# A change to a kernel

A Trainium2 kernel in raw Bass. Each change is traced through the code before it is run; then its result is given, and at the end why.

## The inputs

From the reference program:

~~~python
D_MODEL = 1024
BATCH = 1
SEQ = 256
DEPTH = 2
D_MIX = D_MODEL
D_MLSTM = D_MIX // 2
D_S5 = D_MIX - D_MLSTM
MLSTM_HEADS = 4
MLSTM_HEAD_DIM = D_MLSTM // MLSTM_HEADS
MLSTM_CHUNK = 64
CONV_WIDTH = 4
S5_GROUP = 16
S5_GROUPS = D_S5 // S5_GROUP
S5_STATE = 64
D_FF_DENSE = 2816
N_EXPERTS = 8
TOP_K = 2
D_FF_EXPERT = 3584
N_DENSE = (DEPTH + 1) // 2
N_MOE = DEPTH // 2
RMS_EPS = 1e-6
PROJ_SPLITS = (D_MLSTM, 2 * D_MLSTM, 3 * D_MLSTM, 4 * D_MLSTM,
               4 * D_MLSTM + MLSTM_HEADS, 4 * D_MLSTM + 2 * MLSTM_HEADS)
PROJ_COLS = 4 * D_MLSTM + 2 * MLSTM_HEADS + D_S5
kernel_name = "hybrid_mlstm_s5_moe_trunk"
~~~

The reference program's inputs, by name, type and shape:

~~~text
x: float32 [1, 256, 1024]
norm_mix: float32 [2, 1024]
w_in: float32 [2, 1024, 2568]
conv_qk: float32 [2, 4, 1024]
b_igate: float32 [2, 4]
b_fgate: float32 [2, 4]
norm_mlstm: float32 [2, 512]
s5_a_re: float32 [2, 32, 64]
s5_a_im: float32 [2, 32, 64]
s5_log_dt: float32 [2, 32]
s5_b_re: float32 [2, 32, 64, 16]
s5_b_im: float32 [2, 32, 64, 16]
s5_c_re: float32 [2, 32, 16, 64]
s5_c_im: float32 [2, 32, 16, 64]
s5_d: float32 [2, 512]
w_glu: float32 [2, 512, 512]
norm_s5: float32 [2, 512]
w_out: float32 [2, 1024, 1024]
norm_ffn: float32 [2, 1024]
ffn_w_gate: float32 [1, 1024, 2816]
ffn_w_up: float32 [1, 1024, 2816]
ffn_w_down: float32 [1, 2816, 1024]
moe_w_router: float32 [1, 1024, 8]
moe_b_router: float32 [1, 8]
moe_w_gate: float32 [1, 8, 1024, 3584]
moe_w_up: float32 [1, 8, 1024, 3584]
moe_w_down: float32 [1, 8, 3584, 1024]
norm_final: float32 [1024]
~~~

## The kernel

This version passes the check below. Parts that the changes do not touch are left out, as marked.

~~~python
from contextlib import ExitStack
import math
import numpy as np
import concourse.bass as bass
from concourse import mybir
F32 = mybir.dt.float32
F32R = mybir.dt.float32r
I32 = mybir.dt.int32
ALU = mybir.AluOpType
ACT = mybir.ActivationFunctionType
AX = mybir.AxisListType.X
P = 128
SEQ, DM = 256, 1024
NT = SEQ // P
KT = DM // P
DEPTH = 2
DH = 128
NH = 4
DML = NH * DH
DS5 = DM - DML
CW = 4
GP = 16
NS = 64
NG = DS5 // GP
CT = DS5 // P
PAIRS = NG // 2
PPC = PAIRS // CT
FD = 2816
FT = FD // P
NE = 8
FE = 3584
GW = 512
NJ = FE // GW
EPS = 1e-6
IF0 = 4 * DML
U0 = IF0 + 2 * NH
QK = 2 * DML // P
# ... lines 38 to 42 left out
SPLIT = 7
PER_ITEM = 6 * NJ
SPLITS = 2 * PER_ITEM
def item_halves():
    order = []
# ... lines 48 to 52 left out
def part_no(kind, j, z=0):
    return 2 * item_halves().index((kind, j, z // 2)) + z % 2
def ffn_parts():
    order = []
# ... lines 57 to 70 left out
GELU_A = 0.044715
GELU_B = math.sqrt(2.0 / math.pi)
VEC_ROWS = [("norm_mix", KT), ("conv", CW * QK), ("norm_mlstm", NH), ("s5_d", CT), ("norm_s5", CT), ("norm_ffn", KT)]
VEC_PER = sum(n for _, n in VEC_ROWS)
def vec_col(l, name, i=0):
    at = l * VEC_PER
    for n, rows in VEC_ROWS:
        if n == name:
            return at + i
        at += rows
# ... lines 81 to 88 stand in the diff
    def lo(name, who):
        out.append((name, who, turn["lo"] % 4))
        turn["lo"] += 1
    def hi(name, who):
        out.append((name, who, 4 + turn["hi"] % 4))
        turn["hi"] += 1
# ... lines 95 to 102 left out
    for l in range(DEPTH):
# ... lines 104 to 110 left out
        y = 0
        for i in range(PAIRS):
            for n in mixer_steps(l).get(i, []):
                out.append((n, "V" if n[0] == "if" else "A", 4 + turn["hi"] % 2))
                turn["hi"] += 1
# ... lines 116 to 141 stand in the diff
        if l == 0:
            for f in range(FT):
                lo(("gu", f), "V")
            for t in range(NT):
                for c in range(2):
                    out.append((("ffn", t, c), "V", 4 + 2 * t + c))
        else:
            out.append((("router",), "V", 4))
            out.append((("pos",), "V", 5))
    return out
# ... lines 152 to 158 stand in the diff
            n += name[0] != "y"
            self.at[name] = (n, who, count[who], bank)
            self.before[name] = last.get(bank)
            last[bank] = name
        self.last = last
# ... lines 164 to 171 left out
def trunk_kernel(nc, x, norm_mix, w_in, conv_qk, b_igate, b_fgate, norm_mlstm, s5_a_re, s5_a_im, s5_log_dt,
# ... lines 173 to 179 left out
    with ctx:
        def sb(name, shape, dt=F32):
            return ctx.enter_context(nc.sbuf_tensor(name, shape, dt))
        def sem(name):
            return ctx.enter_context(nc.semaphore(name))
        ring = sb("ring", [P, RING, CHUNK])
        arena = sb("arena", [P, 20000])
        arena_end = nc.sbuf_base
        x_res = sb("x_res", [P, NT, DM])
        hn = sb("hn", [P, NT, DM])
        hnT = sb("hnT", [P, KT, SEQ])
        hnT_end = nc.sbuf_base
        ident = sb("ident", [P, P])
        ones = sb("ones", [P, P])
# ... lines 194 to 199 stand in the diff
        vec = sb("vec", [P, DEPTH * VEC_PER])
        s5p = sb("s5p", [P, 3, DEPTH, PAIRS])
        bT = sb("bT", [P, 2, CT, P])
        cT = sb("cT", [P, 3, CT, P])
# ... lines 204 to 207 left out
        b_if = sb("b_if", [NH, DEPTH, 2])
        small = sb("small", [P, 64])
        at = [0]
        def carve(shape, base=None):
            n = int(np.prod(shape))
            a = at[0] if base is None else base
            if base is None:
                at[0] += n
            assert a + n <= 20000, (a, n)
            v = arena[:, a:a + n]
            letters = "abcd"[:len(shape)]
            if len(shape) > 1:
                v = v.rearrange(f"p ({' '.join(letters)}) -> p {' '.join(letters)}",
                                **{k: s for k, s in zip(letters[1:], shape[1:])})
            return v
# ... lines 223 to 226 left out
        qk = carve([QK, SEQ])
        v_aug = carve([NT, NH, DH + 1])
        o_gate = carve([NT, DML])
        uT = carve([CT, SEQ])
# ... lines 231 to 237 stand in the diff
        state = carve([2, SEQ])
        back = carve([2, 2, 2, SEQ])
        mix_end = at[0]
        mixT = hn[:, :, :].rearrange("p t d -> p (t d)").rearrange("p (k t) -> p k t", t=SEQ)
# ... lines 242 to 248 stand in the diff
        b_blk = carve([2, PAIRS, 2, GP], pbase)
        b_tmp = carve([4, PAIRS, GP], pbase + 4 * PAIRS * GP)
        c_dup = carve([2, CT, 2, NS], pbase + 8 * PAIRS * GP)
        vec_rows = carve([P], 0)
# ... lines 253 to 301 left out
        ffn_x_hi = sem("ffn_x_hi")
        ffn_x_lo = sem("ffn_x_lo")
        ffn_hi = sem("ffn_hi")
        ffn_lo = sem("ffn_lo")
# ... lines 306 to 312 stand in the diff
        pool_chain = sem("pool_chain")
        ms_ready = sem("ms_ready")
        rs_ready = sem("rs_ready")
        hn_ready = sem("hn_ready")
# ... lines 317 to 324 left out
        back_used = sem("back_used")
        conv_ready = sem("conv_ready")
        qk_ready = sem("qk_ready")
        g_in = sem("g_in")
        g_out = sem("g_out")
        gate_rows = sem("gate_rows")
        y_in = sem("y_in")
        y_tanh = sem("y_tanh")
        y_ready = sem("y_ready")
        glu_ready = sem("glu_ready")
        dec_ready = sem("dec_ready")
        score_ready = sem("score_ready")
        hm_ready = sem("hm_ready")
        mixed_s5 = sem("mixed_s5")
# ... lines 339 to 362 left out
        def bank(name):
            return ps[banks.at[name][3]]
        def arrived(eng, name):
            if name[0] == "y":
                eng.wait_ge(back_used, PAIRS * name[1] + PPC * (name[2] + 1))
            else:
                eng.wait_ge(product_ready, banks.at[name][0])
        def wait_drained(eng, name):
            _, who, n, _ = banks.at[name]
            eng.wait_ge(drained[who], n)
        def open_bank(eng, name):
            if banks.before[name]:
                wait_drained(eng, banks.before[name])
        def chunk(name):
            return ring[:, chunk_no[name] % RING, :]
        def chunk_wait(eng, name):
            n = chunk_no[name]
            eng.wait_ge(ring_full[n % RING], 16 * (n // RING + 1))
        def wait_unused(eng, c):
            kind, i = c[0], c[1]
            if kind in ("fg", "fu", "fd"):
                f = min((i + 1) * GW // P, FT) - 1
                eng.wait_ge(ffn_lo, f_parts.index((kind, f)) + 1)
                return
            last = {"u": ("u", i, 1), "q": ("qk", i, 1), "k": ("qk", i, 3), "v": ("v", i, 1), "o": ("o", i, 1),
# ... lines 388 to 390 left out
        def ffn_raw(n):
            kind, f = f_parts[n]
# ... lines 393 to 397 left out
        def ffn_split(n, w):
            part = w[:, n % SPLIT, :]
# ... lines 400 to 407 left out
        def part_used(eng, it, kind, j, z=3):
            eng.wait_ge(split_used, it * SPLITS + (part_no(kind, j, z) + 1))
        def v3(ap, k):
            return ap.rearrange("p (k n) -> p k n", k=k)
        block = ctx.enter_context(nc.Block())
        @block.sync
        def _(sp):
            sp.dma_start(x_res[:, :, :], x.rearrange("b (t p) d -> p (b t) d", p=P)).then_inc(s_x, 16)
            rows = {"norm_mix": norm_mix, "norm_mlstm": norm_mlstm, "s5_d": s5_d, "norm_s5": norm_s5,
                    "norm_ffn": norm_ffn}
            for l in range(DEPTH):
                for name, n in VEC_ROWS:
                    a = vec_col(l, name)
                    if name == "conv":
                        src = conv_qk[l].rearrange("w (k p) -> (w k) p", p=P)
# ... lines 423 to 506 left out
        def _(pool):
            chain = [0]
            def link(ins):
                chain[0] += 1
                ins.then_inc(pool_chain, 1)
                pool.wait_ge(pool_chain, chain[0])
# ... lines 513 to 530 left out
            def rsqrt(cols):
                nc.gpsimd.tensor_tensor(small[:, cols], small[:, cols], neg_half[:, 0:cols.stop - cols.start],
                                        ALU.pow).then_inc(rs_ready, 1)
# ... lines 534 to 552 left out
            for l in range(DEPTH):
# ... lines 554 to 558 left out
                wait_drained(pool, ("ss", l))
# ... lines 560 to 567 left out
        def _(act):
            chain = [0]
            def link(ins):
                chain[0] += 1
                ins.then_inc(act_chain, 1)
                act.wait_ge(act_chain, chain[0])
            def prep(l):
                act.wait_ge(prep_in, 3 * l + 1)
                nc.scalar.activation(fac[:, 0, :], s5p[:, 2, l, :], ACT.Exp).then_inc(fac_act, 1)
                act.wait_ge(prep_in, 3 * l + 2)
                nc.scalar.activation(fac[:, 1, :], fac[:, 4, :], ACT.Exp).then_inc(fac_act, 1)
                act.wait_ge(prep_in, 3 * l + 3)
                nc.scalar.activation(fac[:, 2, :], fac[:, 5, :], ACT.Sin).then_inc(fac_act, 1)
                nc.scalar.activation(fac[:, 3, :], fac[:, 6, :], ACT.Sin, scale=-1.0,
                                     bias=half_pi[:, 0:1]).then_inc(fac_act, 1)
                for i, n in enumerate(("b_re", "b_im")):
                    arrived(act, (n, l))
                    nc.scalar.activation(bT[:, i, :, :], v3(bank((n, l))[:, :], CT),
                                         ACT.Copy).then_inc(drained["A"], 1)
            def xT(l, what):
                for j in (1, 3):
# ... lines 589 to 593 left out
                    ins.then_inc(drained["A"], 1)
            def trig_pair(l, i2):
# ... lines 596 to 600 left out
                link(nc.scalar.activation(phase[:, 1, :, :], phase[:, 0, :, :], ACT.Abs))
                nc.scalar.activation(trig[:, b, :, 1, :], phase[:, 0, :, :], ACT.Sin, scale=SIN_SCALE)
                nc.scalar.activation(trig[:, b, :, 0, :], phase[:, 1, :, :], ACT.Sin, scale=-SIN_SCALE,
                                     bias=half_pi[:, 0:1])
# ... lines 605 to 610 stand in the diff
                    nc.scalar.activation(uT[:, 2 * i:2 * i + 2, :], v3(bank(("u", l, i))[:, :], 2),
                                         ACT.Copy).then_inc(drained["A"], 1)
                trig_pair(l, 0)
                trig_pair(l, 1)
                for i in range(PAIRS):
                    for n in mixer_steps(l).get(i, []):
                        if n[0] == "if":
                            continue
                        arrived(act, n)
                        src = bank(n)[:, :]
# ... lines 621 to 626 stand in the diff
                        else:
                            nc.scalar.activation(o_gate[:, n[2], :], src, ACT.Tanh,
                                                 scale=0.5).then_inc(drained["A"], 1)
                    if i % 2 == 1 and i // 2 + 2 < PAIRS // 2:
                        trig_pair(l, i // 2 + 2)
                    if i in (5, 7, 9, 11):
                        m = (i - 5) // 2
# ... lines 634 to 659 stand in the diff
                        c = vec_col(l, "norm_mlstm", 2 * i + k)
                        ins = nc.scalar.activation(mixT[:, 2 * i + k, :], bank(("hmT", l, i))[:, k * SEQ:(k + 1) * SEQ],
                                                   ACT.Copy, scale=vec[:, c:c + 1])
                    ins.then_inc(drained["A"], 1)
            def ffn_high(n):
                kind, f = f_parts[n]
                chunk_wait(act, (kind, f * P // GW))
# ... lines 667 to 671 left out
                nc.scalar.activation(ffn_split(n, w_hi), ffn_raw(n), ACT.Copy).then_inc(ffn_hi, 1)
            prep(0)
            for l in range(DEPTH):
# ... lines 675 to 678 left out
                if l == 0:
                    wait_drained(act, ("oh", 0, NT - 1, 1))
# ... lines 681 to 684 left out
                if l == 0:
                    for j in range(4):
                        wait_drained(act, ("xT", 0, 1, j))
                        k = slice(2 * j, 2 * j + 2)
                        nc.scalar.activation(hnT_hi[:, k, :], hnT[:, k, :], ACT.Copy).then_inc(ffn_x_hi, 1)
                    for n in range(SPLIT, len(f_parts) + SPLIT):
                        kind, f = f_parts[n - SPLIT]
# ... lines 692 to 700 left out
            nc.scalar.activation(rt[:, 8, :, 0:1], rt[:, 7, :, 0:1], ACT.Exp).then_inc(route_exp, 1)
# ... lines 702 to 706 left out
            def hidden_out(it, j):
                act.wait_ge(e_tr, it * NJ + (j + 1))
                nc.scalar.activation(hidT_hi[:, :, :], v3(ps[4][:, :], 4), ACT.Copy).then_inc(a_hT, 1)
            def y_out(it):
                part_used(act, it, "d", NJ - 1)
                nc.scalar.activation(ye[:, 0:512], ps[6][:, :], ACT.Copy)
                nc.scalar.activation(ye[:, 512:1024], ps[7][:, :], ACT.Copy).then_inc(a_ye, 1)
            def split(it, q, first):
# ... lines 715 to 718 left out
                nc.scalar.activation(w_hi[:, q % SPLIT, :], raw_part(q), ACT.Copy).then_inc(hi_ready, 1)
            def item(it, first=False):
                for q in range(SPLITS):
# ... lines 722 to 731 left out
                    if q == after_part(part_no("u", 1, 3)):
                        act.wait_ge(e_pt, it + 1)
                        nc.scalar.activation(pickT, v3(ps[5][:, 0:SEQ], NT), ACT.Copy).then_inc(a_pt, 1)
                    split(it, q, first)
            wait_drained(act, ("oh", 1, NT - 1, 1))
# ... lines 737 to 744 left out
            last = n_over + (NE - 1)
# ... lines 746 to 748 left out
        def _(dve):
            V = nc.vector
            chain = [0]
            def link(ins):
                chain[0] += 1
                ins.then_inc(dve_chain, 1)
                dve.wait_ge(dve_chain, chain[0])
# ... lines 756 to 767 left out
            def xT(l, what):
                for j in (0, 2):
# ... lines 770 to 774 left out
                    ins.then_inc(drained["V"], 1)
            def prep(l):
# ... lines 777 to 828 left out
                for i, n in enumerate(("c_re", "c_im")):
                    arrived(dve, (n, l))
                    src = bank((n, l))[:, :].rearrange("p (k g c) -> p k g c", g=2, c=GP)
# ... lines 832 to 837 left out
                    ins.then_inc(drained["V"], 1)
            def s5_tile(l, i):
# ... lines 840 to 846 left out
                ins.then_inc(drained["V"], 1)
# ... lines 848 to 853 left out
                if n >= 2:
                    dve.wait_ge(back_used, n - 1)
                V.tensor_tensor(back[:, n % 2, 0, :, :], state[:, :, :], trig[:, b, k, 0:2, :], ALU.mult)
                V.tensor_tensor(back[:, n % 2, 1, :, :], state[:, :, :], trig[:, b, k, 1:3, :],
                                ALU.mult).then_inc(tile_done, 1)
            def y_tile(l, c):
                arrived(dve, ("y", l, c))
# ... lines 861 to 867 stand in the diff
                    for k in (2 * m, 2 * m + 1):
                        col = vec_col(l, "conv", w * QK + k)
                        src = qk_pre[:, k, w:w + SEQ]
                        if w == 0:
                            ins = V.tensor_scalar(qk[:, k, :], src, vec[:, col:col + 1], None, ALU.mult)
                        else:
                            ins = V.scalar_tensor_tensor(out=qk[:, k, :], in0=src, scalar=vec[:, col:col + 1],
                                                         in1=qk[:, k, :], op0=ALU.mult, op1=ALU.add)
# ... lines 876 to 897 stand in the diff
                    arrived(dve, ("num", l, h - 2))
# ... lines 899 to 908 stand in the diff
                                       in1=dec[:, h % 2, :], op0=ALU.mult, op1=ALU.mult).then_inc(drained["V"], 1)
            def head_out(l, h):
                arrived(dve, ("num", l, h))
                num = v3(bank(("num", l, h))[:, :], 2)
                e = small[:, 32 + 2 * NH:32 + 4 * NH].rearrange("p (t h) -> p t h", t=NT)[:, :, h:h + 1]
                d = small[:, 48 + 2 * h:50 + 2 * h].unsqueeze(2)
                link(V.scalar_tensor_tensor(out=d, in0=num[:, :, DH:DH + 1], scalar=-1.0, in1=e, op0=ALU.mult,
                                            op1=ALU.max))
                link(V.scalar_tensor_tensor(out=d, in0=num[:, :, DH:DH + 1], scalar=1.0, in1=d, op0=ALU.mult,
                                            op1=ALU.max))
                link(V.reciprocal(d, d))
                for t in range(NT):
                    ins = V.tensor_scalar(hm[:, t, h, :], num[:, t, 0:DH], small[:, 48 + 2 * h + t:49 + 2 * h + t],
                                          None, ALU.mult)
                ins.then_inc(drained["V"], 1)
                wait_drained(dve, ("num", l, h))
                for t in range(NT):
                    ins = V.tensor_tensor_reduce(out=rot[:, 0, 0, t * P:(t + 1) * P], in0=hm[:, t, h, :],
                                                 in1=hm[:, t, h, :], scale=1.0, scalar=0.0, op0=ALU.mult,
                                                 op1=ALU.add, accum_out=small[:, 16 + t * NH + h:17 + t * NH + h])
                return ins
# ... lines 930 to 936 left out
            def ffn_hidden(f):
# ... lines 938 to 941 left out
                    dve.wait_ge(ffn_hid, f)
                V.tensor_tensor(f_hid, f_silu[:, f % 2, :], bank(("gu", f))[:, SEQ:2 * SEQ],
                                ALU.mult).then_inc(drained["V"], 1)
                wait_drained(dve, ("gu", f))
# ... lines 946 to 951 stand in the diff
            arrived(dve, ("vec",))
            V.tensor_copy(vec[:, :], bank(("vec",))[:, 0:DEPTH * VEC_PER]).then_inc(drained["V"], 1)
            arrived(dve, ("s5p",))
            V.tensor_copy(s5p[:, :, :, :].rearrange("p a l g -> p (a l g)"),
                          bank(("s5p",))[:, 0:3 * DEPTH * PAIRS]).then_inc(drained["V"], 1)
# ... lines 957 to 959 left out
            prep(0)
            dve.wait_ge(s_x, 16)
            for l in range(DEPTH):
                norm(4 * l + 1)
# ... lines 964 to 995 stand in the diff
                                           in0=ysT[:, 2 * i:2 * i + 2, :].rearrange("p a b -> p (a b)"), scalar=1.0,
                                           in1=gT[:, 2 * i:2 * i + 2, :].rearrange("p a b -> p (a b)"),
# ... lines 998 to 1020 stand in the diff
                        c = 16 + t * NH + h
# ... lines 1022 to 1033 stand in the diff
                        xs = x_res[:, t, 512 * c:512 * c + 512]
                        wait_drained(dve, ("os", l, t, c))
                        V.tensor_tensor(xs, bank(("oh", l, t, c))[:, :], xs, ALU.add).then_inc(drained["V"], 1)
                wait_drained(dve, ("oh", l, NT - 1, 1))
                if l == 0:
# ... lines 1039 to 1044 left out
                if l == 0:
# ... lines 1046 to 1056 left out
                    for t in range(NT):
                        for c in range(2):
                            arrived(dve, ("ffn", t, c))
                            xs = x_res[:, t, 512 * c:512 * c + 512]
                            V.tensor_tensor(xs, bank(("ffn", t, c))[:, :], xs, ALU.add).then_inc(drained["V"], 1)
# ... lines 1062 to 1072 left out
            V.tensor_tensor(R(0), bank(("router",))[:, 0:NT * NE].rearrange("p (t e) -> p t e", t=NT), row(b_rt[:, :]),
                            ALU.add).then_inc(drained["V"], 1)
# ... lines 1075 to 1194 left out
        def _(pe):
            M = nc.tensor.matmul
            def done(ins):
                ins.then_inc(product_ready, 1)
# ... lines 1199 to 1235 left out
            def mixer(l):
                have_hnT(l, 0)
                chunk_wait(pe, ("u", l))
# ... lines 1239 to 1253 left out
                for i in range(PAIRS):
                    for n in mixer_steps(l).get(i, []):
                        if n[0] == "if":
                            pe.wait_ge(s_wif, 16 * (l + 1))
                            open_bank(pe, n)
                            for m in range(2):
                                for k in range(KT):
# ... lines 1261 to 1266 stand in the diff
                            a = (n[2] % 2) * 2 * P
                            done(channels(n, v3(chunk(c), KT), (a, a + P)))
                        else:
                            chunk_wait(pe, (n[0], l))
# ... lines 1271 to 1282 left out
                        wait_drained(pe, ("c_im", l))
                    pe.wait_ge(tile_done, n + 1)
                    r = slice(32 * j, 32 * j + 32)
                    for q, (m, a, b) in enumerate(((0, 0, 0), (1, 0, 1), (2, 1, 0), (2, 1, 1))):
# ... lines 1287 to 1363 stand in the diff
                                     ident[0:DEPTH * VEC_PER, 0:DEPTH * VEC_PER]))
            pe.wait_ge(dt_wide, 1)
            done(nc.tensor.transpose(bank(("s5p",))[:, 0:96], s5_rows[0:96, :], ident[0:96, 0:96]))
            prep(0)
            for l in range(DEPTH):
# ... lines 1369 to 1375 left out
                if l == 0:
                    def down(f):
# ... lines 1378 to 1380 left out
                        hi, lo = ffn_split(n, w_hi), ffn_split(n, w_lo)
# ... lines 1382 to 1396 left out
                    for f in range(FT):
                        open_bank(pe, ("gu", f))
                        for m, c in enumerate(("fg", "fu")):
                            n = f_parts.index((c, f))
                            pe.wait_ge(ffn_lo, n + 1)
                            hi, lo = ffn_split(n, w_hi), ffn_split(n, w_lo)
# ... lines 1403 to 1439 left out
            def swiglu(it, kind, j, b):
                for z in range(4):
                    q = part_no(kind, j, z)
                    pe.wait_ge(lo_ready, it * SPLITS + (q + 1))
                    hi, lo = v3(w_hi[:, q % SPLIT, :], 2), v3(w_lo[:, q % SPLIT, :], 2)
# ... lines 1445 to 1517 left out
def kernel(**inputs):
# ... lines 1519 to 1524 left out
    for name in _INS:
        a = _np.ascontiguousarray(inputs[name])
        arrays[f"in_{name}_dram"] = a
        args.append(nc.dram_tensor(f"in_{name}_dram", a.shape, _mybir.dt.from_np(a.dtype), kind="ExternalInput").ap())
    for i, (shape, dtype) in enumerate(_OUTS):
        dt = _mybir.dt.from_np(_np.dtype(dtype))
        args.append(nc.dram_tensor(f"out_{i}_dram", shape, dt, kind="ExternalOutput").ap())
# ... lines 1532 to 1535 left out
~~~

## The check

Each version is built for the chip and then run in the instruction-level simulator with its race detector on. The run must end, and the outputs must be finite and agree with the reference within bounds. A version can fail by a data race, a semaphore race, a deadlock, NaN or inf, wrong values, a read of memory that it has not written, or a refusal by the build. The simulator fills memory that was never written with NaN and refuses most reads of bytes that still belong to an earlier tile.

## Change 1, to the kernel above

~~~diff
--- before.py
+++ after.py
@@ -81,8 +81,13 @@
     raise KeyError(name)
 def mixer_steps(l):
     proj = {0: [("if", l)], 2: [("qk", l, 0)], 4: [("qk", l, 1)], 6: [("qk", l, 2)], 8: [("qk", l, 3)],
-            10: [("v", l, 0)], 12: [("v", l, 1)], 14: [("o", l, 0)], 15: [("o", l, 1)]}
+            10: [("v", l, 0)], 11: [("tr", l)], 12: [("v", l, 1)], 14: [("o", l, 0)], 15: [("o", l, 1)]}
     return proj
+def mixer_tail(l):
+    order = [("mu", l, 0), ("mu", l, 1), ("sc", l, 0), ("sc", l, 1), ("z", l, 0), ("z", l, 1), ("num", l, 0),
+             ("mu", l, 2), ("sc", l, 2), ("num", l, 1), ("mu", l, 3), ("sc", l, 3), ("num", l, 2), ("ss", l),
+             ("os", l, 0, 0), ("num", l, 3), ("os", l, 0, 1), ("os", l, 1, 0), ("os", l, 1, 1)]
+    return order + [("hmT", l, i) for i in range(2)] + [("oh", l, t, c) for t in range(NT) for c in range(2)]
 def products():
     out = [(("vec",), "V", 0), (("s5p",), "V", 1)]
     turn = {"lo": 0, "hi": 0}
@@ -116,26 +121,11 @@
             if i + 4 < PAIRS:
                 lo(("bu", l, i + 4), "V")
             if i % PPC == PPC - 1:
-                out.append((("y", l, i // PPC), "V", 6 + y % 2))
+                out.append((("y", l, i // PPC), "Y", 6 + y % 2))
                 y += 1
-        hi(("tr", l), "A")
-        for i in range(2):
-            lo(("z", l, i), "A")
-        for h in range(NH):
-            hi(("mu", l, h), "V")
-            hi(("sc", l, h), "V")
-            if h:
-                lo(("num", l, h - 1), "V")
-        lo(("num", l, NH - 1), "V")
-        hi(("ss", l), "V")
-        for t in range(NT):
-            for c in range(2):
-                hi(("os", l, t, c), "V")
-        for i in range(2):
-            lo(("hmT", l, i), "A")
-        for t in range(NT):
-            for c in range(2):
-                lo(("oh", l, t, c), "V")
+        for n in mixer_tail(l):
+            kind = n[0]
+            (lo if kind in ("z", "num", "os") else hi)(n, "A" if kind in ("z", "ss", "hmT") else "V")
         if l == 0:
             prep(1)
         norm(l, 1)
@@ -152,7 +142,7 @@
 class Banks:
     def __init__(self):
         self.at, self.before = {}, {}
-        last, count = {}, {"V": 0, "A": 0}
+        last, count = {}, {"V": 0, "A": 0, "Y": 0}
         n = 0
         for name, who, bank in products():
             count[who] += 1
@@ -194,6 +184,7 @@
         lower = sb("lower", [P, P])
         cmask = sb("cmask", [P, SEQ])
         times = sb("times", [P, SEQ])
+        gate_max = sb("gate_max", [NH, SEQ])
         head_pick = sb("head_pick", [NH, NH, P])
         neg_half = sb("neg_half", [P, NT * NH])
         half_pi = sb("half_pi", [P, 1])
@@ -231,7 +222,6 @@
         gT = carve([CT, SEQ])
         ysT = carve([CT, SEQ])
         hm = carve([NT, NH, DH])
-        trig_at = at[0]
         trig = carve([2, 2, 3, SEQ])
         rot = carve([2, 2, SEQ])
         drive = carve([2, SEQ])
@@ -242,7 +232,8 @@
         sbase = mix_end - 2 * 2 * 2 * SEQ
         dec = carve([2, SEQ + P], sbase)
         scr = carve([2, SEQ + P], sbase + 2 * (SEQ + P))
-        gates = carve([10, SEQ], trig_at)
+        gates = hm[0:NH, :, :, :].rearrange("p a b c -> p (a b c)") \
+            .rearrange("p (r t) -> p r t", r=4)
         pbase = mix_end - 8 * SEQ - 2 * SEQ - 2 * SEQ - 4 * SEQ
         b_raw = sb("b_raw", [P, 2, PAIRS, GP])
         c_raw = sb("c_raw", [P, 2, CT, NS])
@@ -306,7 +297,7 @@
         ffn_used = sem("ffn_used")
         ffn_hid = sem("ffn_hid")
         product_ready = sem("product_ready")
-        drained = {"V": sem("drained_v"), "A": sem("drained_a")}
+        drained = {"V": sem("drained_v"), "A": sem("drained_a"), "Y": sem("drained_y")}
         consts = sem("consts")
         dve_chain = sem("dve_chain")
         act_chain = sem("act_chain")
@@ -605,6 +596,15 @@
                 ins = nc.scalar.activation(trig[:, b, :, 2, :], phase[:, 1, :, :], ACT.Sin, scale=-SIN_SCALE,
                                            bias=half_pi[:, 0:1])
                 ins.then_inc(trig_ready, 1)
+            def gelu_square(l, c):
+                wait_drained(act, ("y", l, c))
+                nc.scalar.activation(gT[:, c, :], ysT[:, c, :], ACT.Square).then_inc(y_in, 1)
+            def gelu_tanh(l, c):
+                act.wait_ge(y_tanh, CT * l + c + 1)
+                nc.scalar.activation(gT[:, c, :], gT[:, c, :], ACT.Tanh, scale=GELU_B).then_inc(y_ready, 1)
+            def dec_exp(l, h):
+                wait_drained(act, ("mu", l, h))
+                nc.scalar.activation(dec[:, h % 2, :], dec[:, h % 2, :], ACT.Exp).then_inc(dec_ready, 1)
             def mixer(l):
                 for i in range(2):
                     arrived(act, ("u", l, i))
@@ -621,6 +621,9 @@
                         if n[0] == "qk":
                             dst = qk_pre[:, 2 * n[2]:2 * n[2] + 2, CW - 1:]
                             nc.scalar.activation(dst, v3(src, 2), ACT.Copy).then_inc(drained["A"], 1)
+                        elif n[0] == "tr":
+                            nc.scalar.activation(small[:, 32:32 + 4 * NH], src[:, 0:4 * NH],
+                                                 ACT.Copy).then_inc(drained["A"], 1)
                         elif n[0] == "v":
                             nc.scalar.activation(v_aug[:, n[2], :, 0:DH], v3(src, NH),
                                                  ACT.Copy).then_inc(drained["A"], 1)
@@ -634,26 +637,30 @@
                         act.wait_ge(conv_ready, 4 * l + m + 1)
                         nc.scalar.activation(qk[:, 2 * m:2 * m + 2, :], qk[:, 2 * m:2 * m + 2, :],
                                              ACT.Silu).then_inc(qk_ready, 1)
-                for c in range(CT):
-                    wait_drained(act, ("y", l, c))
-                    nc.scalar.activation(gT[:, c, :], ysT[:, c, :], ACT.Square).then_inc(y_in, 1)
-                    act.wait_ge(y_tanh, CT * l + c + 1)
-                    nc.scalar.activation(gT[:, c, :], gT[:, c, :], ACT.Tanh, scale=GELU_B).then_inc(y_ready, 1)
-                act.wait_ge(g_in, 2 * l + 1)
-                link(nc.scalar.activation(gates[0:NH, 2, :], gates[0:NH, 1, :], ACT.Exp))
-                nc.scalar.activation(gates[0:NH, 3, :], gates[0:NH, 2, :], ACT.Ln, bias=1.0).then_inc(g_out, 1)
-                act.wait_ge(g_in, 2 * l + 2)
-                nc.scalar.activation(gates[0:NH, 8, :], gates[0:NH, 7, :], ACT.Exp).then_inc(gate_rows, 1)
-                arrived(act, ("tr", l))
-                nc.scalar.activation(small[:, 32:32 + 4 * NH], bank(("tr", l))[:, 0:4 * NH],
-                                     ACT.Copy).then_inc(drained["A"], 1)
+                    if i == 3:
+                        act.wait_ge(g_in, 2 * l + 1)
+                        link(nc.scalar.activation(gates[:, 1, :], gates[:, 1, :], ACT.Exp))
+                        nc.scalar.activation(gates[:, 1, :], gates[:, 1, :], ACT.Ln, bias=1.0).then_inc(g_out, 1)
+                    if i == 5:
+                        act.wait_ge(g_in, 2 * l + 2)
+                        nc.scalar.activation(gates[:, 0, :], gates[:, 0, :], ACT.Exp).then_inc(gate_rows, 1)
+                    if i % PPC == 1 and i > PPC:
+                        gelu_square(l, i // PPC - 1)
+                    if i % PPC == 3 and i > PPC:
+                        gelu_tanh(l, i // PPC - 1)
+                gelu_square(l, CT - 1)
+                gelu_tanh(l, CT - 1)
+                dec_exp(l, 0)
+                dec_exp(l, 1)
                 for i in range(2):
                     arrived(act, ("z", l, i))
                     nc.scalar.activation(ysT[:, 2 * i:2 * i + 2, :], v3(bank(("z", l, i))[:, :], 2), ACT.Tanh,
                                          scale=0.25).then_inc(drained["A"], 1)
-                for h in range(NH):
-                    wait_drained(act, ("mu", l, h))
-                    nc.scalar.activation(dec[:, h % 2, :], dec[:, h % 2, :], ACT.Exp).then_inc(dec_ready, 1)
+                dec_exp(l, 2)
+                arrived(act, ("ss", l))
+                nc.scalar.activation(small[:, 8:8 + NT], bank(("ss", l))[:, 0:NT], ACT.Copy, scale=1.0 / DS5,
+                                     bias=16.0 * EPS).then_inc(drained["A"], 1)
+                dec_exp(l, 3)
                 for i in range(2):
                     arrived(act, ("hmT", l, i))
                     for k in range(2):
@@ -861,7 +868,15 @@
                 col = vec_col(l, "s5_d", c)
                 V.scalar_tensor_tensor(out=ysT[:, c, :], in0=uT[:, c, :], scalar=vec[:, col:col + 1],
                                        in1=bank(("y", l, c))[:, 0:SEQ], op0=ALU.mult,
-                                       op1=ALU.add).then_inc(drained["V"], 1)
+                                       op1=ALU.add).then_inc(drained["Y"], 1)
+            def gelu_inner(l, c):
+                dve.wait_ge(y_in, CT * l + c + 1)
+                link(V.tensor_scalar(gT[:, c, :], gT[:, c, :], GELU_A, 1.0, ALU.mult, ALU.add))
+                V.tensor_tensor(gT[:, c, :], gT[:, c, :], ysT[:, c, :], ALU.mult).then_inc(y_tanh, 1)
+            def gelu_outer(l, c):
+                dve.wait_ge(y_ready, CT * l + c + 1)
+                V.scalar_tensor_tensor(out=gT[:, c, :], in0=gT[:, c, :], scalar=1.0, in1=ysT[:, c, :],
+                                       op0=ALU.add, op1=ALU.mult).then_inc(glu_ready, 1)
             def conv(l, m):
                 wait_drained(dve, ("qk", l, m))
                 for w in range(CW):
@@ -876,22 +891,28 @@
                     if w < CW - 1:
                         link(ins)
                 ins.then_inc(conv_ready, 1)
-            def gate_sums(l):
-                G = lambda i: gates[0:NH, i, :]
-                link(V.tensor_scalar(G(0), G(0), b_if[:, l, 1:2], None, ALU.add))
+            def gate_start(l):
+                G = lambda i: gates[:, i, :]
+                arrived(dve, ("if", l))
+                rows = v3(bank(("if", l))[0:NH, :], 2)
+                V.tensor_copy(G(3), rows[:, 0, :])
+                V.tensor_scalar(G(0), rows[:, 1, :], b_if[:, l, 1:2], None, ALU.add).then_inc(drained["V"], 1)
+                wait_drained(dve, ("if", l))
                 V.scalar_tensor_tensor(out=G(1), in0=G(0), scalar=-1.0, in1=G(0), op0=ALU.mult,
                                        op1=ALU.min).then_inc(g_in, 1)
+            def gate_sums(l):
+                G = lambda i: gates[:, i, :]
                 dve.wait_ge(g_out, l + 1)
-                link(V.scalar_tensor_tensor(out=G(4), in0=G(0), scalar=0.0, in1=G(3), op0=ALU.min,
+                link(V.scalar_tensor_tensor(out=G(0), in0=G(0), scalar=0.0, in1=G(1), op0=ALU.min,
                                             op1=ALU.subtract))
-                link(V.tensor_tensor_scan(G(5), ones[0:NH, 0:1].to_broadcast([NH, SEQ]), G(4), 0.0,
+                link(V.tensor_tensor_scan(G(2), ones[0:NH, 0:1].to_broadcast([NH, SEQ]), G(0), 0.0,
                                           ALU.mult, ALU.add))
-                link(V.scalar_tensor_tensor(out=G(6), in0=G(9), scalar=b_if[:, l, 0:1], in1=G(5), op0=ALU.add,
+                link(V.scalar_tensor_tensor(out=G(3), in0=G(3), scalar=b_if[:, l, 0:1], in1=G(2), op0=ALU.add,
                                             op1=ALU.subtract))
-                link(V.tensor_tensor_scan(G(2), G(6), G(6), 0.0, ALU.max, ALU.max))
-                V.scalar_tensor_tensor(out=G(7), in0=G(5), scalar=-1.0, in1=G(2), op0=ALU.mult,
+                link(V.tensor_tensor_scan(gate_max[:, :], G(3), G(3), 0.0, ALU.max, ALU.max))
+                V.scalar_tensor_tensor(out=G(0), in0=G(2), scalar=-1.0, in1=gate_max[:, :], op0=ALU.mult,
                                        op1=ALU.subtract).then_inc(g_in, 1)
-            def head(l, h):
+            def head_decay(l, h):
                 arrived(dve, ("mu", l, h))
                 mu = bank(("mu", l, h))
                 if h >= 2:
@@ -899,10 +920,12 @@
                 a0, a1 = small[:, 32 + h:33 + h], small[:, 32 + NH + h:33 + NH + h]
                 if h == 0:
                     wait_drained(dve, ("tr", l))
+                    arrived(dve, ("y", l, CT - 1))
                 V.scalar_tensor_tensor(out=dec[:, h % 2, 0:SEQ], in0=mu[:, 0:SEQ], scalar=a0, in1=cmask[:, :],
                                        op0=ALU.add, op1=ALU.min)
                 V.scalar_tensor_tensor(out=dec[:, h % 2, SEQ:], in0=mu[:, P:SEQ], scalar=a1, in1=cmask[:, 0:P],
                                        op0=ALU.add, op1=ALU.min).then_inc(drained["V"], 1)
+            def head_score(l, h):
                 arrived(dve, ("sc", l, h))
                 dve.wait_ge(dec_ready, NH * l + h + 1)
                 V.scalar_tensor_tensor(out=scr[:, h % 2, :], in0=bank(("sc", l, h))[:, 0:SEQ + P], scalar=DH ** -0.5,
@@ -946,6 +969,12 @@
                 link(V.tensor_copy(f_hid_hi[:, f % 3, :], f_hid))
                 V.tensor_tensor(f_hid_lo[:, f % 3, :], f_hid, f_hid_hi[:, f % 3, :].bitcast(F32),
                                 ALU.subtract).then_inc(ffn_hid, 1)
+            def out_s5(l, t, c):
+                arrived(dve, ("os", l, t, c))
+                dve.wait_ge(rs_ready, 4 * l + 2)
+                xs = x_res[:, t, 512 * c:512 * c + 512]
+                V.scalar_tensor_tensor(out=xs, in0=bank(("os", l, t, c))[:, :], scalar=small[:, 8 + t:9 + t],
+                                       in1=xs, op0=ALU.mult, op1=ALU.add).then_inc(drained["V"], 1)
             dve.wait_ge(s_par, 16 * (2 * len(VEC_ROWS) + 5))
             V.tensor_copy(s5_rows[64:96, :].rearrange("p (h s) -> p h s", h=2),
                           dt_rows[64:96, :].unsqueeze(2).to_broadcast([32, 2, NS])).then_inc(dt_wide, 1)
@@ -964,32 +993,32 @@
                 xT(l, 0)
                 for i in range(PAIRS):
                     s5_tile(l, i)
-                    if i % PPC == PPC - 1 and i // PPC:
-                        y_tile(l, i // PPC - 1)
+                    c = i // PPC - 1
+                    if c >= 0 and i % PPC == 1:
+                        y_tile(l, c)
+                    if c >= 0 and i % PPC == 2:
+                        gelu_inner(l, c)
+                    if c >= 0 and i % PPC == 3:
+                        gelu_outer(l, c)
                     if i == 3:
-                        arrived(dve, ("if", l))
-                        gb = bank(("if", l))
-                        V.tensor_copy(hm[0:NH, 0, :, :].rearrange("p a b -> p (a b)"),
-                                      gb[0:NH, :]).then_inc(drained["V"], 1)
+                        gate_start(l)
+                    if i == 5:
+                        gate_sums(l)
                     if i in (4, 6, 8, 10):
                         conv(l, (i - 4) // 2)
                 y_tile(l, CT - 1)
-                for c in range(CT):
-                    dve.wait_ge(y_in, CT * l + c + 1)
-                    link(V.tensor_scalar(gT[:, c, :], gT[:, c, :], GELU_A, 1.0, ALU.mult, ALU.add))
-                    V.tensor_tensor(gT[:, c, :], gT[:, c, :], ysT[:, c, :], ALU.mult).then_inc(y_tanh, 1)
-                    dve.wait_ge(y_ready, CT * l + c + 1)
-                    V.scalar_tensor_tensor(out=gT[:, c, :], in0=gT[:, c, :], scalar=1.0, in1=ysT[:, c, :],
-                                           op0=ALU.add, op1=ALU.mult).then_inc(glu_ready, 1)
-                dve.wait_ge(back_used, PAIRS * (l + 1))
-                wait_drained(dve, ("if", l))
-                kept = v3(hm[0:NH, 0, :, :].rearrange("p a b -> p (a b)"), 2)
-                V.tensor_copy(gates[0:NH, 9, :], kept[:, 0, :])
-                link(V.tensor_copy(gates[0:NH, 0, :], kept[:, 1, :]))
-                gate_sums(l)
+                head_decay(l, 0)
+                gelu_inner(l, CT - 1)
+                head_decay(l, 1)
+                gelu_outer(l, CT - 1)
+                head_score(l, 0)
+                head_score(l, 1)
                 for t in range(NT):
                     wait_drained(dve, ("o", l, t))
-                    link(V.tensor_scalar(o_gate[:, t, :], o_gate[:, t, :], 0.5, 0.5, ALU.mult, ALU.add))
+                    ins = V.tensor_scalar(o_gate[:, t, :], o_gate[:, t, :], 0.5, 0.5, ALU.mult, ALU.add)
+                link(ins)
+                head_out(l, 0)
+                head_decay(l, 2)
                 for i in range(2):
                     wait_drained(dve, ("z", l, i))
                     V.scalar_tensor_tensor(out=ysT[:, 2 * i:2 * i + 2, :].rearrange("p a b -> p (a b)"),
@@ -998,23 +1027,21 @@
                                            op0=ALU.add, op1=ALU.mult).then_inc(dve_chain, 1)
                     chain[0] += 1
                 dve.wait_ge(dve_chain, chain[0])
-                V.tensor_tensor(gT[:, :, :].rearrange("p a b -> p (a b)"), ysT[:, :, :].rearrange("p a b -> p (a b)"),
-                                ysT[:, :, :].rearrange("p a b -> p (a b)"), ALU.mult)
                 for c in range(CT):
                     col = vec_col(l, "norm_s5", c)
-                    ins = V.tensor_scalar(mixT[:, CT + c, :], ysT[:, c, :], vec[:, col:col + 1], None, ALU.mult)
-                ins.then_inc(mixed_s5, 1)
-                for h in range(NH):
-                    head(l, h)
-                    if h:
-                        head_out(l, h - 1)
-                ins = head_out(l, NH - 1)
-                link(ins)
-                arrived(dve, ("ss", l))
-                V.tensor_scalar(small[:, 8:8 + NT], bank(("ss", l))[:, 0:NT], 1.0 / DS5, 16.0 * EPS, ALU.mult,
-                                ALU.add).then_inc(drained["V"], 1)
+                    V.tensor_scalar(mixT[:, CT + c, :], ysT[:, c, :], vec[:, col:col + 1], None, ALU.mult)
+                V.tensor_tensor(gT[:, :, :].rearrange("p a b -> p (a b)"), ysT[:, :, :].rearrange("p a b -> p (a b)"),
+                                ysT[:, :, :].rearrange("p a b -> p (a b)"), ALU.mult).then_inc(mixed_s5, 1)
+                head_score(l, 2)
+                head_out(l, 1)
+                head_decay(l, 3)
+                head_score(l, 3)
+                head_out(l, 2)
+                out_s5(l, 0, 0)
+                link(head_out(l, NH - 1))
                 V.tensor_scalar(small[:, 16:16 + NT * NH], small[:, 16:16 + NT * NH], 1.0 / DH, EPS, ALU.mult,
                                 ALU.add).then_inc(ms_ready, 1)
+                out_s5(l, 0, 1)
                 dve.wait_ge(rs_ready, 4 * l + 3)
                 for t in range(NT):
                     for h in range(NH):
@@ -1022,12 +1049,8 @@
                         ins = V.scalar_tensor_tensor(out=hm[:, t, h, :], in0=hm[:, t, h, :], scalar=small[:, c:c + 1],
                                                      in1=o_gate[:, t, h * DH:(h + 1) * DH], op0=ALU.mult, op1=ALU.mult)
                 ins.then_inc(hm_ready, 1)
-                for t in range(NT):
-                    for c in range(2):
-                        arrived(dve, ("os", l, t, c))
-                        xs = x_res[:, t, 512 * c:512 * c + 512]
-                        V.scalar_tensor_tensor(out=xs, in0=bank(("os", l, t, c))[:, :], scalar=small[:, 8 + t:9 + t],
-                                               in1=xs, op0=ALU.mult, op1=ALU.add).then_inc(drained["V"], 1)
+                out_s5(l, 1, 0)
+                out_s5(l, 1, 1)
                 for t in range(NT):
                     for c in range(2):
                         arrived(dve, ("oh", l, t, c))
@@ -1261,6 +1284,15 @@
                                     ins = M(bank(n)[0:NH, m * SEQ:(m + 1) * SEQ], w_if[:, k, m * NH:(m + 1) * NH],
                                             hnT[:, k, :], start=(k == 0), stop=(k == KT - 1))
                             done(ins)
+                        elif n[0] == "tr":
+                            pe.wait_ge(gate_rows, l + 1)
+                            open_bank(pe, n)
+                            for m, src in enumerate((3, 0)):
+                                for t in range(NT):
+                                    a = (2 * m + t) * NH
+                                    ins = nc.tensor.transpose(bank(n)[:, a:a + NH],
+                                                              gates[:, src, t * P:(t + 1) * P], ident[0:NH, 0:NH])
+                            done(ins)
                         elif n[0] == "qk":
                             c = ("q" if n[2] < 2 else "k", l)
                             chunk_wait(pe, c)
@@ -1287,77 +1319,68 @@
                         ins = M(bank(("y", l, c))[r, 0:SEQ], cT[:, m, c, 32 * j:32 * j + 32], back[:, n % 2, a, b, :],
                                 start=(q == 0), stop=(q == 3))
                     ins.then_inc(back_used, 1)
-                pe.wait_ge(gate_rows, l + 1)
-                open_bank(pe, ("tr", l))
-                for m, src in enumerate((6, 8)):
-                    for t in range(NT):
-                        a = (2 * m + t) * NH
-                        ins = nc.tensor.transpose(bank(("tr", l))[:, a:a + NH],
-                                                  gates[0:NH, src, t * P:(t + 1) * P], ident[0:NH, 0:NH])
-                done(ins)
-                chunk_wait(pe, ("glu", l))
-                pe.wait_ge(glu_ready, CT * (l + 1))
-                w = v3(chunk(("glu", l))[:, 0:DS5 * CT], CT)
-                for i in range(2):
-                    n = ("z", l, i)
-                    open_bank(pe, n)
-                    for m in range(2):
-                        a = (2 * i + m) * P
-                        for k in range(CT):
-                            ins = M(bank(n)[:, m * SEQ:(m + 1) * SEQ], w[:, k, a:a + P], gT[:, k, :],
-                                    start=(k == 0), stop=(k == CT - 1))
-                    done(ins)
-                def numerator(h):
-                    n = ("num", l, h)
-                    open_bank(pe, n)
-                    wait_drained(pe, ("sc", l, h))
-                    num = v3(bank(n)[:, :], 2)
-                    s = scr[:, h % 2, :]
-                    M(num[:, 0, 0:DH + 1], s[:, 0:P], v_aug[:, 0, h, :], start=True, stop=True)
-                    M(num[:, 1, 0:DH + 1], s[:, P:SEQ], v_aug[:, 0, h, :], start=True, stop=False)
-                    done(M(num[:, 1, 0:DH + 1], s[:, SEQ:], v_aug[:, 1, h, :], start=False, stop=True))
-                pe.wait_ge(qk_ready, 4 * (l + 1))
-                for h in range(NH):
-                    n = ("mu", l, h)
-                    open_bank(pe, n)
-                    done(M(bank(n)[:, 0:SEQ], head_pick[:, h, :], gates[0:NH, 2, :], start=True, stop=True))
-                    n = ("sc", l, h)
-                    open_bank(pe, n)
-                    M(bank(n)[:, 0:SEQ], qk[:, NH + h, 0:P], qk[:, h, :], start=True, stop=True)
-                    done(M(bank(n)[:, SEQ:SEQ + P], qk[:, NH + h, P:SEQ], qk[:, h, P:SEQ], start=True, stop=True))
-                    if h:
-                        numerator(h - 1)
-                numerator(NH - 1)
-                pe.wait_ge(mixed_s5, l + 1)
-                n = ("ss", l)
-                open_bank(pe, n)
-                for t in range(NT):
-                    for c in range(CT):
-                        ins = M(bank(n)[:, t:t + 1], gT[:, c, t * P:(t + 1) * P], ones[:, 0:1],
-                                start=(c == 0), stop=(c == CT - 1))
-                done(ins)
-                for part, k0 in (("os", CT), ("oh", 0)):
-                    if part == "oh":
-                        pe.wait_ge(hm_ready, l + 1)
-                        for i in range(2):
-                            n = ("hmT", l, i)
-                            open_bank(pe, n)
-                            for k in range(2):
-                                for t in range(NT):
-                                    ins = nc.tensor.transpose(bank(n)[:, k * SEQ + t * P:k * SEQ + (t + 1) * P],
-                                                              hm[:, t, 2 * i + k, :], ident[:, :])
-                            done(ins)
-                        for i in range(2):
-                            wait_drained(pe, ("hmT", l, i))
-                    for t in range(NT):
-                        for c in range(2):
-                            n = (part, l, t, c)
-                            chunk_wait(pe, ("out", l, c))
-                            open_bank(pe, n)
-                            for k in range(4):
-                                ins = M(bank(n)[:, :], mixT[:, k0 + k, t * P:(t + 1) * P],
-                                        v3(chunk(("out", l, c)), KT)[:, k0 + k, :], start=(k == 0), stop=(k == 3))
-                            done(ins)
+                for n in mixer_tail(l):
+                    kind = n[0]
+                    if kind == "mu":
+                        open_bank(pe, n)
+                        done(M(bank(n)[:, 0:SEQ], head_pick[:, n[2], :], gate_max[:, :], start=True, stop=True))
+                    elif kind == "sc":
+                        h = n[2]
+                        if h == 0:
+                            pe.wait_ge(qk_ready, 4 * (l + 1))
+                        open_bank(pe, n)
+                        M(bank(n)[:, 0:SEQ], qk[:, NH + h, 0:P], qk[:, h, :], start=True, stop=True)
+                        done(M(bank(n)[:, SEQ:SEQ + P], qk[:, NH + h, P:SEQ], qk[:, h, P:SEQ], start=True, stop=True))
+                    elif kind == "num":
+                        h = n[2]
+                        open_bank(pe, n)
+                        wait_drained(pe, ("sc", l, h))
+                        num = v3(bank(n)[:, :], 2)
+                        s = scr[:, h % 2, :]
+                        M(num[:, 0, 0:DH + 1], s[:, 0:P], v_aug[:, 0, h, :], start=True, stop=True)
+                        M(num[:, 1, 0:DH + 1], s[:, P:SEQ], v_aug[:, 0, h, :], start=True, stop=False)
+                        done(M(num[:, 1, 0:DH + 1], s[:, SEQ:], v_aug[:, 1, h, :], start=False, stop=True))
+                    elif kind == "z":
+                        if n[2] == 0:
+                            chunk_wait(pe, ("glu", l))
+                            pe.wait_ge(glu_ready, CT * (l + 1))
+                        w = v3(chunk(("glu", l))[:, 0:DS5 * CT], CT)
+                        open_bank(pe, n)
+                        for m in range(2):
+                            a = (2 * n[2] + m) * P
+                            for k in range(CT):
+                                ins = M(bank(n)[:, m * SEQ:(m + 1) * SEQ], w[:, k, a:a + P], gT[:, k, :],
+                                        start=(k == 0), stop=(k == CT - 1))
+                        done(ins)
+                    elif kind == "ss":
+                        pe.wait_ge(mixed_s5, l + 1)
+                        open_bank(pe, n)
+                        for t in range(NT):
+                            for c in range(CT):
+                                ins = M(bank(n)[:, t:t + 1], gT[:, c, t * P:(t + 1) * P], ones[:, 0:1],
+                                        start=(c == 0), stop=(c == CT - 1))
+                        done(ins)
+                    elif kind == "hmT":
+                        if n[2] == 0:
+                            pe.wait_ge(hm_ready, l + 1)
+                        open_bank(pe, n)
+                        for k in range(2):
+                            for t in range(NT):
+                                ins = nc.tensor.transpose(bank(n)[:, k * SEQ + t * P:k * SEQ + (t + 1) * P],
+                                                          hm[:, t, 2 * n[2] + k, :], ident[:, :])
+                        done(ins)
+                    else:
+                        k0 = CT if kind == "os" else 0
+                        if n[0:1] + n[2:] == ("oh", 0, 0):
+                            for i in range(2):
+                                wait_drained(pe, ("hmT", l, i))
+                        t, c = n[2:]
+                        chunk_wait(pe, ("out", l, c))
+                        open_bank(pe, n)
+                        for k in range(4):
+                            ins = M(bank(n)[:, :], mixT[:, k0 + k, t * P:(t + 1) * P],
+                                    v3(chunk(("out", l, c)), KT)[:, k0 + k, :], start=(k == 0), stop=(k == 3))
+                        done(ins)
             pe.wait_ge(consts, 1)
             pe.wait_ge(s_par, 16 * (2 * len(VEC_ROWS) + 5))
             done(nc.tensor.transpose(bank(("vec",))[:, 0:DEPTH * VEC_PER], vec_rows[0:DEPTH * VEC_PER, :],
~~~

### Trace

1. Hunks in order.
 - `mixer_steps` gains `("tr", l)` at pair 11, and `mixer_tail` gives one order for the tail.
 - `products()` gives "y" its own drain class and takes the tail from `mixer_tail`: z, num and os in banks 0-3, mu, sc, ss, hmT and oh in banks 4-7. "ss" moves to class "A".
 - `Banks` counts "Y", `drained` gains `drained_y`, and `gate_max` [NH, SEQ] is new in SBUF.
 - `gates` becomes 4 rows on `hm[0:NH]`; `trig_at` goes.
 - ACT: gate Exp/Ln at i=3, row Exp at i=5, tr copy at 11, GELU halves inside the pair loop, `dec_exp` split up, and the ss scaling.
 - DVE: y drains on "Y"; `gelu_inner/outer`, `gate_start/sums`, `head_decay/score` and `out_s5` are split and reordered.
 - PE: tr in the pair loop, then a loop over the tail.

2. Sizes. `hm` is 2*4*128 = 1024 floats, exactly 4 rows of 256, so `r=4` fits. PAIRS=16, CT=4 and PPC=4. `gate_max` costs 1 KiB per partition. RING and several buffers are left out, so the space total cannot be formed.

3. Does DVE raise `drained["V"]` in list order? In the pair loop the list has bu0..3, `if`, bu4 and onwards. DVE runs s5_tile 0..3, then `gate_start`, then tile 4. The tail list for V is mu0, mu1, sc0, sc1, num0, mu2, sc2, num1, mu3, sc3, num2, os00, num3, os01, os10, os11, then oh. DVE issues decay0, decay1, score0, score1, out0, decay2, score2, out1, decay3, score3, out2, `out_s5(l, 0, 0)`, out3, os01, os10, os11. These are identical. Moving y to i=5, 9, 13 and the end would have broken this count, but `then_inc(drained["Y"], 1)` removes y from it.

4. Class A lists u, qk0..3, v0, tr, v1, o0, o1, z0, z1, ss, hmT0, hmT1. ACT meets tr at 11 between v0 at 10 and v1 at 12, then z, then ss after `dec_exp(l, 2)`, then hmT. The order agrees. Class Y is 0,1,2,3 per layer on both sides.

5. Gate arithmetic. Row 3 takes `rows[:, 0, :]` (input gate) and row 0 takes `rows[:, 1, :]` plus bias. Row 1 = min(-f, f), and ACT makes it ln(1+exp). Row 0 = min(f,0) - row 1, row 2 is its running sum, row 3 = i + b - sum, `gate_max` its running max, and row 0 = -sum - max, then Exp. The old tr sources 6 and 8 are now `(3, 0)`; the mu source was row 2 and is now `gate_max`. Values are unchanged, and no row is overwritten while still needed: the old row 1 is dead after the subtract. The first `wait_drained(dve, ("if", l))` orders row 0 before the min. The DMA behind `b_if` is left out.

6. Do gates in `hm` collide with head outputs? `head_out(l, 0)` writes `hm[:, t, 0, :]`, bytes of rows 0 and 2. `head_decay(l, 0)` has `wait_drained(dve, ("tr", l))`, so PE has finished the transposes and ACT its Exp. mu reads come from the separate buffer. In layer 1, `gate_start` comes after layer 0's oh arrivals, hence after the hmT reads.

7. `dec` and `scr` start at mix_end - 2048, which is `back`, and use 1536 floats. The removed `dve.wait_ge(back_used, PAIRS * (l + 1))` is replaced by `arrived(dve, ("y", l, CT - 1))`, which waits 16*l + 4*4, the same number. It precedes the first dec write. The bytes under `trig` no longer hold gates.

8. Pair loop, first trips. PE makes `if` at i=0. DVE after tile 3 runs `gate_start` and raises g_in to 2l+1. ACT at i=3 issues `trig_pair(3)`, then waits on that g_in; tile 3 needs only trig pair 1, already issued. At i=5 DVE runs tile 5, y0, then `gate_sums`, with g_out coming from ACT at i=3. ACT at i=5 needs conv_ready 4l+1 (DVE i=4), g_in 2l+2 and y0's drain, all reachable. DVE tile 6 needs trig pair 3, issued at ACT i=3.

9. Middle trip. At DVE i=6, `gelu_inner(0)` needs y_in from ACT i=5. At i=7 `gelu_outer(0)` needs ACT i=7, which waits for tile 7, conv_ready 4l+2 from DVE i=6, and y_tanh from i=6. No cycle. PE at pair 8 needs bank 6 from y0, drained at i=5. At i=11 PE waits for gate_rows, raised at ACT i=5, and ACT takes tr before `trig_pair(7)`; DVE tile 11 needs only trig pair 5.

10. Last trip. DVE i=15 waits for `gelu_tanh(2)` behind ACT's o1 drain. PE issues o1 at pair 15 after pair 14's y product, whose back tile exists. Closed by the same kind of offset.

11. Tail circularity. PE issues mu0, mu1, sc0, sc1 before z waits on glu_ready. DVE does decay0, inner(3), decay1, outer(3); ACT does square(3), tanh(3), then dec_exp 0 and 1. `y_ready` needs inner(3), which needs only mu0. z can proceed.

12. ACT waits for ss before `dec_exp(l, 3)`. Can ss depend on head 3's exp? PE needs mu3, sc3 and num2 first. num2 needs sc2 drained, which needs dec_exp(2), already issued. sc3's bank is sc1's, and ss's bank is mu2's. mixed_s5 is raised before `head_score(l, 2)`. num3, the only one needing sc3 drained, follows os00. No cycle.

13. Bank reuse. Low order: z0 z1 num0 num1 | num2 os00 num3 os01 | os10 os11. Each predecessor (z0, z1, num0, num1, num2, os00) drains before the later one is needed. High order: mu2 takes mu0's bank, sc2 mu1's, mu3 sc0's, hmT0 sc2's, hmT1 mu3's, oh00 sc3's, oh01 ss's. `open_bank` names the right class, so no PE write meets an engine read in one bank.

14. `scr` reuse: `head_decay` for h=2 and 3 keeps `arrived(dve, ("num", l, h - 2))`, before score h writes `scr[:, h % 2]`. dec[0] is rewritten after score0, which waited for its Exp.

15. The gT square overwrites PE's z operand. DVE has waited for z0 and z1 drained, hence both products completed. mixT writes precede the square carrying `mixed_s5`; the VectorE queue is strict FIFO by the Trainium skill's PSUM page, but that page names issue and not visibility to another engine. The earlier code put the same single increment after the same group, merely on another member; by the Trainium skill's VectorE page the pipe empties before the next op if that op is held, and the signal comes at the end of the last. That supports the coverage.

16. ss on ACT: `ACT.Copy` with immediate scale 1/512 and bias 16e-6. The Trainium skill's ScalarE page allows immediate scale and bias on an ACTIVATE, and ACT may read PSUM. Whether the builder wants a constant tile for this bias cannot be read here. Pool waits on ("ss", l), now resolved to class A, then raises rs_ready, which `out_s5` awaits at 4l+2. ms_ready comes after out_s5(0,0), and Pool's ss step does not need it.

17. `small[:, 32:48]` is now written at i=11. Its last readers are layer 0's heads, ordered through PE and the tiles. The o_gate pair links on its last instruction; the reader comes many waited instructions later.

18. Weighing: counts, banks, aliases and circular waits all close. The riskiest new access is the gates overlay on `hm`, closed by `wait_drained(dve, ("tr", l))`. What remains is unseen: the space total, the builder's handling of the Copy bias, and omitted waits. The forecast is a pass.

Verdict before the run: it passes the check (chance of passing: 82 in 100).

### Result

The version passed the check.

## Why change 1 passed

A near version failed with a data race:

~~~text
RaceCondition: Single-core race (core 0)
READ(arena) without proper synchronization with prior op WRITE(arena) which is DVE instruction #252, but this READ is only synchronized with DVE instructions through #251.
Prior Instruction I-3329 : DVE TensorScalarPtr wait:S[dec_ready]>=1 out=[dt.float32@arena_set+18720:[[20000, 128], [1, 384]]] in=[dt.float32@ps5_set:[[512, 128], [1, 384]], 0.08838834764831845, dt.float32@arena_set+17952:[[20000, 128], [1, 384]]] op0=AluOpType.mult reverse0=False op1=AluOpType.mult reverse1=False apply_transpose=False is_tensor_scalar_addr=False is_scalar_tensor_tensor=True is_tensor_tensor_scan=False negate_second_output=False  update:S[drained_v]++1
[cut]
~~~

From that version to this one:

~~~diff
--- before.py
+++ after.py
@@ -85,5 +85,5 @@
     return proj
 def mixer_tail(l):
-    order = [("mu", l, 0), ("sc", l, 0), ("mu", l, 1), ("sc", l, 1), ("z", l, 0), ("z", l, 1), ("num", l, 0),
+    order = [("mu", l, 0), ("mu", l, 1), ("sc", l, 0), ("sc", l, 1), ("z", l, 0), ("z", l, 1), ("num", l, 0),
              ("mu", l, 2), ("sc", l, 2), ("num", l, 1), ("mu", l, 3), ("sc", l, 3), ("num", l, 2), ("ss", l),
              ("os", l, 0, 0), ("num", l, 3), ("os", l, 0, 1), ("os", l, 1, 0), ("os", l, 1, 1)]
~~~

The sharpest risk is that one counter, `drained["V"]`, stands for many drains. `wait_drained` waits for a product's position among the products of its drain class in `products()`, so every V drain must be issued by DVE in that list's order. This is a rule of the code. Here the list begins mu0, mu1, sc0, sc1, and DVE issues `head_decay(l, 0)`, `head_decay(l, 1)`, `head_score(l, 0)`, `head_score(l, 1)`. The rest of the tail matches too. The moved y drains are kept out of the count by `then_inc(drained["Y"], 1)`.

The near version listed mu0, sc0, mu1, sc1 while DVE still did both decays first. Then sc0's number was second of the tail, a value that `head_decay(l, 1)` already reaches. PE's `wait_drained(pe, ("sc", l, 0))` before num0 could pass before `scr[:, 0]` was written. The message fits: DVE #252 waits `dec_ready` >= 1, takes `dec` at 17952 and writes 384 floats at 18720, and the reader is ordered only through #251, one short. The reader is not named; likely it is num0's first matmul, which takes `s[:, 0:P]`.

The other risk, gates on `hm`, is held by `wait_drained(dve, ("tr", l))` and by mu reading `gate_max`.

The trace in hindsight. Step 3 decided it: the V list and DVE's issue order were compared over the whole tail, exactly what the near version broke. Step 11, "which needs only mu0", is false: `gelu_inner` waits for `y_in`, so for `gelu_square(l, CT - 1)` and y3's drain too. Step 12, num3 "the only one needing sc3 drained", is false: oh00 reuses sc3's bank, as step 13 says. Step 15 takes "the pipe empties" as support; the Trainium skill's VectorE page calls that DRAIN not a data-visibility fence. Steps 9 and 10 rest partly on left-out waits in `trig_pair` and PE's pair loop, and step 16 on Pool's. The result settles the space total and the Copy bias for the build and simulator; the chip is not run.

To carry over. When products are reordered under a shared drain counter whose wait values come from a list, compare that list, entry by entry, with the order in which the draining engine issues its increments; one swap makes a wait pass one drain early.
